# Transformer block: state-space/mLSTM mixer, feed-forward, sixteen-head attention, MLP

A Trainium2 kernel in Tile, and a series of changes to it. Each change is traced through the code, then its result is given.

The kernel runs a mixer, a feed-forward layer, attention and an MLP, with most operands split into a high and a low float32r part and each product formed from several matmuls. In `attn` the loop over `h` interleaves three generators: `softmax` builds the probabilities of one head in `p`, `mix` transposes those of an earlier head and multiplies them by the values in `po`, and `fill` supplies projections, gates and partial output products. `stacks` prepares queries and keys for two heads at a time, and `normed` normalises finished pairs from `oT` into `yh` and `yl` (or `xh` and `xl`), which the output products read. TensorE does the matmuls and transposes, ScalarE copies and exponentials, VectorE and GpSimd the elementwise work.

## The inputs

The reference program's inputs, by name, type and shape:

~~~text
x: float32 [1, 512, 1024]
meta_tokens: float32 [16, 1024]
g_mix_pre: float32 [1, 1024]
g_mix_post: float32 [1, 1024]
w_in: float32 [1, 1024, 4616]
b_gates: float32 [1, 8]
ssm_lambda_re: float32 [1, 32, 64]
ssm_lambda_im: float32 [1, 32, 64]
ssm_b_re: float32 [1, 32, 64, 16]
ssm_b_im: float32 [1, 32, 64, 16]
ssm_c_re: float32 [1, 32, 16, 64]
ssm_c_im: float32 [1, 32, 16, 64]
ssm_d: float32 [1, 32, 16]
ssm_log_dt: float32 [1, 32]
w_ssm_glu: float32 [1, 512, 512]
w_qk_conv: float32 [1, 4, 1024]
b_qk_conv: float32 [1, 1024]
g_head_norm: float32 [1, 512]
w_branch_ssm: float32 [1, 512, 1024]
w_branch_mlstm: float32 [1, 512, 1024]
w_out: float32 [1, 1024, 1024]
g_ffn_pre: float32 [1, 1024]
g_ffn_post: float32 [1, 1024]
w_ffn_gate: float32 [1, 1024, 2816]
w_ffn_up: float32 [1, 1024, 2816]
w_ffn_conv: float32 [1, 3, 2816]
b_ffn_conv: float32 [1, 2816]
w_ffn_down: float32 [1, 2816, 1024]
attn_norm_2: float32 [1, 1024]
w_in_2: float32 [1, 1024, 3462]
b_forget_2: float32 [1, 6]
q_gain_2: float32 [1, 16, 64]
k_gain_2: float32 [1, 16, 64]
out_gain_2: float32 [1, 1024]
w_out_2: float32 [1, 1024, 1024]
mlp_norm_2: float32 [1, 1024]
w_up_2: float32 [1, 1024, 4096]
w_down_2: float32 [1, 4096, 1024]
~~~

## The kernel

This version passes the check below. Parts that the changes do not touch are left out, as marked.

~~~python
import math
from contextlib import ExitStack
import numpy as np
import concourse.bass as bass
import concourse.tile as tile
from concourse import mybir
from concourse._compat import with_exitstack
F = mybir.dt.float32
R = mybir.dt.float32r
I32 = mybir.dt.int32
AF = mybir.ActivationFunctionType
OP = mybir.AluOpType
PSUM = bass.MemoryType.PSUM
D = 1024
L = 528
S = 512
HF = 258
EPS = 1e-6
NEG = -1e30
G, NP, GH, NCH = 32, 64, 16, 66
VEC = {}
_n = 0
# ... lines 23 to 30 left out
NVEC = _n
# ... lines 32 to 37 left out
    def cols(a):
        a = a.reshape(-1)
        return a.reshape(-1, 128).T
    vec = np.zeros((128, NVEC), f4)
    def put(name, a):
        b, e = VEC[name]
        vec[: a.shape[0], b : b + a.shape[1]] = a
# ... lines 45 to 67 left out
    def tiles(w):
        k, m = w.shape
        return w.reshape(k // 128, 128, m // 128, 128).transpose(2, 1, 0, 3).reshape(m // 128, 128, k)
# ... lines 71 to 88 left out
    def tok(w):
        return w.reshape(8, 128, 256).transpose(1, 0, 2).reshape(128, 2048)
# ... lines 91 to 107 left out
OUT_SHAPE = (8, 128, S)
class Core:
    def __init__(self, tc, ctx, I, O, dbg=False):
# ... lines 111 to 114 left out
        self.cp = ctx.enter_context(tc.tile_pool(name="const", bufs=1))
        self.wp = ctx.enter_context(tc.tile_pool(name="weights", bufs=2))
        self.xp = ctx.enter_context(tc.tile_pool(name="xn", bufs=1))
        self.sp = ctx.enter_context(tc.tile_pool(name="small", bufs=2))
        self.ones = self.cp.tile([128, 1], F, name="ones")
        nc.vector.memset(self.ones, 1.0)
        self.vec = self.cp.tile([128, NVEC], F, name="vec")
        nc.scalar.dma_start(self.vec, I["vec"])
        warm = self.cp.tile([128, 1], F, name="warm")
        nc.scalar.activation(warm, self.ones, AF.Square)
        self.idn = self.cp.tile([128, 128], F, name="idn")
# ... lines 126 to 128 left out
        self.m4 = self.cp.tile([128, 128], F, name="m4")
        self.mB = self.cp.tile([16, 128], F, name="mB")
# ... lines 131 to 134 left out
        self.xh = self.xp.tile([128, 8, L], R, name="xh")
        self.xl = self.xp.tile([128, 8, L], R, name="xl")
    def dump(self, name, hi, lo=None):
        if not self.dbg or "dbg_" + name not in self.O:
            return
        o = self.O["dbg_" + name]
        self.nc.sync.dma_start(o[0], hi.bitcast(F) if lo is not None else hi)
        if lo is not None:
            self.nc.sync.dma_start(o[1], lo.bitcast(F))
    def v(self, name, c=0, n=1, p=128):
        b = VEC[name][0]
        return self.vec[:p, b + c : b + c + n]
    def split_w(self, src, n, eng=None):
        nc = self.nc
        self.wi += 1
        wp = self.wpx if self.wpx is not None and self.wi % 2 else self.wp
        raw = self.wp.tile([128, 1024], F, name="wr", tag="wr", bufs=3)
        nc.sync.dma_start(raw[:, :n], src)
        hi = wp.tile([128, 1024], R, name="wh", tag="wh", bufs=2)
        nc.scalar.copy(hi[:, :n], raw[:, :n])
        lo = wp.tile([128, 1024], R, name="wl", tag="wl", bufs=2)
        (eng or nc.vector).tensor_sub(lo[:, :n], raw[:, :n], hi[:, :n].bitcast(F))
        return hi.rearrange("p (k m) -> p k m", m=128), lo.rearrange("p (k m) -> p k m", m=128)
    def mm3(self, outs, w, kt, xh, xl, first=True, last=True):
        hi, lo = w
        for k in range(kt):
            for t, (a, x) in enumerate(((hi, xh), (hi, xl), (lo, xh))):
                for p, o in enumerate(outs):
                    self.nc.tensor.matmul(o, a[:, k, :], x(k, p), start=first and k == 0 and t == 0,
                                          stop=last and k == kt - 1 and t == 2)
    def rsqrt(self, v, n, out=None):
        nc, sp = self.nc, self.sp
        i = sp.tile([128, n], I32, name="rs_i", tag=f"rs_i{n}")
        nc.vector.tensor_scalar(i, v.bitcast(I32), 1, None, op0=OP.logical_shift_right)
        nc.vector.tensor_scalar(i, i, -1, 0x5F3759DF, op0=OP.mult, op1=OP.add)
        h = sp.tile([128, n], F, name="rs_h", tag=f"rs_h{n}")
        nc.vector.tensor_scalar_mul(h, v, -0.5)
        y = i.bitcast(F)
        a = sp.tile([128, n], F, name="rs_a", tag=f"rs_a{n}")
        for it in range(3):
# ... lines 175 to 177 left out
            y2 = out if last and out is not None else sp.tile([128, n], F, name="rs_y", tag=f"rs_y{n}")
            nc.vector.scalar_tensor_tensor(y2, a, 1.5, y, op0=OP.add, op1=OP.mult)
            y = y2
        return y
    def tok_rstd(self, ps, acc, starts, scale=1.0 / D):
        nc, n = self.nc, len(starts)
        for i, a in enumerate(acc):
            self.tok_sum(ps, a, starts, i == 0, i == len(acc) - 1)
        return self.tok_finish(ps, n, scale)
    def tok_sum(self, ps, a, starts, first, last):
        for j, s in enumerate(starts):
            self.nc.tensor.matmul(ps[:, j : j + 1], a[:, s : s + 128], self.ones, start=first and j == 0,
                                  stop=last, skip_group_check=True)
    def tok_finish(self, ps, n, scale=1.0 / D):
        nc = self.nc
        v = self.sp.tile([128, n], F, name="ms", tag=f"ms{n}")
        nc.vector.tensor_scalar(v, ps[:, :n], scale, EPS, op0=OP.mult, op1=OP.add)
        return self.rsqrt(v, n)
    def bcast_cols(self, cols, placed):
        for j, o in placed:
            self.nc.tensor.transpose(o, cols[:, j : j + 1].to_broadcast([128, 128]), self.idn)
    def exp_small(self, x, n):
        nc, sp = self.nc, self.sp
        def t(nm, d=F):
            return sp.tile([128, n], d, name=nm, tag=f"{nm}{n}", bufs=1)
# ... lines 203 to 219 left out
HEADTOK = (14, 270)
def mixer(c):
    nc, tc, I = c.nc, c.tc, c.I
    V, A, P = nc.vector, nc.scalar, nc.gpsimd
    xh, xl = c.xh, c.xl
    with ExitStack() as ctx:
        mp = ctx.enter_context(tc.tile_pool(name="mix", bufs=1))
        pd, pm = c.pd, c.pm
        def dense_ps():
            return pd.tile([128, 2, 512], F, name="d", tag="d")
        def misc():
            return pm.tile([128, 512], F, name="m", tag="m")
        hp = ctx.enter_context(tc.tile_pool(name="heads", bufs=1))
        dr = ctx.enter_context(tc.tile_pool(name="restack", bufs=2, space=bass.MemoryType.DRAM))
        fctx = ctx.enter_context(ExitStack())
        fs = fctx.enter_context(tc.tile_pool(name="front", bufs=1))
        ssm = Ssm(c, hp, fs, misc, dr)
        with tc.tile_pool(name="xin", bufs=7, side="right") as xi:
            xts = []
            for k in range(8):
                xt = xi.tile([128, L], F, name="xt")
# ... lines 241 to 246 left out
            for k in range(8):
                sq = xi.tile([128, L], F, name="sq", tag="sq" if k % 4 else f"acc{k}", bufs=2 if k % 4 else 1)
# ... lines 249 to 254 left out
        rstd = mp.tile([128, L], F, name="rstd")
        rst2 = mp.tile([128, 2, HF], F, name="rst2")
# ... lines 257 to 263 left out
        rstd2v = rstd.rearrange("p (a b) -> p a b", a=2)
        def proj_full(idx, eng=None):
            w = c.split_w(I["w1"][idx], 1024, eng)
            ps = dense_ps()
            c.mm3([ps[:, 0, :264], ps[:, 1, :264]], w, 8,
                  lambda k, p: xh[:, k, 264 * p : 264 * p + 264], lambda k, p: xl[:, k, 264 * p : 264 * p + 264])
            return ps
        def proj_part(src, n=1024, a=None, b=None):
            w = c.split_w(src, n)
            ps = dense_ps()
            if a is None:
                fa = lambda k, p: xh[:, k, HEADTOK[p] : HEADTOK[p] + HF]
                fb = lambda k, p: xl[:, k, HEADTOK[p] : HEADTOK[p] + HF]
            else:
                fa, fb = (lambda k, p: a[:, k, p]), (lambda k, p: b[:, k, p])
            c.mm3([ps[:, 0, :HF], ps[:, 1, :HF]], w, n // 128, fa, fb)
            return ps
        fs2 = fctx.enter_context(tc.tile_pool(name="front2", bufs=1))
# ... lines 282 to 286 left out
        for m in range(4):
            ps = proj_full(m, P)
            u = fs2.tile([128, 8, NCH], F, name="u", tag="sa", bufs=2)
# ... lines 290 to 309 left out
        bp = bctx.enter_context(tc.tile_pool(name="yb", bufs=1))
        ybh = bp.tile([128, 4, 2, HF], R, name="ybh")
        ybl = bp.tile([128, 4, 2, HF], R, name="ybl")
        cctx = ctx.enter_context(ExitStack())
        ml.cp = cctx.enter_context(tc.tile_pool(name="core", bufs=1))
        ml.consts()
        yctx = ctx.enter_context(ExitStack())
        yp = yctx.enter_context(tc.tile_pool(name="ya", bufs=1, side="right"))
        ya = hp.tile([128, 2, 4, 2, HF], R, name="ya", tag="A17")
        yah, yal = ya[:, 0], ya[:, 1]
        mgh = hp.tile([128, 8, 2, HF], R, name="mgh", tag="B18")
        mgl = [None] * 8
        def glu():
# ... lines 323 to 329 left out
            for m in range(4):
                ps = proj_part(I["wglu"][m], 512, yah, yal)
                sg = yp.tile([128, 2, HF], F, name="sg", tag="sg", bufs=2)
# ... lines 333 to 342 left out
        def merge(m):
            sig = []
            for j in range(2):
                ps = proj_part(I["w1"][20 + 2 * m + j])
                sg = hp.tile([128, 2, HF], F, name=f"sg{j}", tag="sig", bufs=6)
# ... lines 348 to 356 left out
            mgl[m] = hp.tile([128, 2, HF], R, name="mgl", tag="qkv", bufs=8)
# ... lines 358 to 377 left out
        c.x1 = y = c.ctx.enter_context(tc.tile_pool(name="resid", bufs=1, side="right")).tile(
            [128, 8, 2, HF], F, name="x1")
        c.wpx = c.fctx.enter_context(tc.tile_pool(name="fweights", bufs=2, side="right"))
        op = ctx.enter_context(tc.tile_pool(name="merge", bufs=2))
# ... lines 382 to 391 left out
        for m in range(8):
            xr = op.tile([128, 2, HF], F, name="xr", tag="xr", bufs=4)
            for p in range(2):
                nc.sync.dma_start(xr[:, p], I["hT"][m][:, HEADTOK[p] : HEADTOK[p] + HF])
            t = op.tile([128, 2, HF], F, name="pt", tag="pt", bufs=2)
# ... lines 397 to 402 left out
        rr = c.xp.tile([128, 2, HF], F, name="ffn_rstd", tag="rrow")
# ... lines 404 to 410 left out
    return rr
def weave(gens, side=None, extra=()):
    n = len(gens) - len(extra)
    live, once = list(gens[:n]), list(gens[n:])
    while live or once:
        for g in list(live):
            if next(g, live) is live:
                live.remove(g)
        if side is not None:
            next(side, None)
        if once:
            next(once.pop(0))
class SumSq:
    def __init__(self, c, pool, n, count):
        self.c, self.pool, self.n, self.count, self.k = c, pool, n, count, 0
        self.parts = []
    def add(self, y, a=1):
        c = self.c
        if self.k == 0:
            sq = self.pool.tile([128, self.n], F, name="nacc", tag="nacc", bufs=1)
        else:
            sq = self.pool.tile([128, self.n], F, name="nsq", tag="nsq", bufs=2)
        c.nc.scalar.activation(sq if a == 1 else sq.rearrange("p (a b) -> p a b", a=a), y, AF.Square)
        if self.k in (0, self.count - 1):
            self.parts.append(sq)
        else:
            c.nc.gpsimd.tensor_add(self.parts[0], self.parts[0], sq)
        self.k += 1
class PostNorm(SumSq):
    def __init__(self, c, pool, n, count=8):
        super().__init__(c, pool, n, count)
    def finish(self, ps, outs, scale=1.0 / D):
        c = self.c
        n = self.n
        starts = (0, 128, 256, 384) if n == 512 else (0, 128, 256, 384, 388)
        cols = c.tok_rstd(ps, self.parts, starts, scale)
        if n == 512:
            c.bcast_cols(cols, [(j, outs[0][:, 128 * j : 128 * j + 128]) for j in range(4)])
        else:
            c.bcast_cols(cols, [(0, outs[0][:, 0:128]), (1, outs[0][:, 128:256]), (2, outs[0][:, 256:384])])
            c.bcast_cols(cols, [(j, outs[1][:, s - 256 : s - 128]) for j, s in ((2, 256), (3, 384), (4, 388))])
        return cols
class PreNorm(SumSq):
    def __init__(self, c, pool, n, g):
        super().__init__(c, pool, n, 8)
        self.g = g
    def split(self, k, x):
        c, n = self.c, self.n
        nc = c.nc
        h, l = (t[:, k, :n].rearrange("p (a b) -> p a b", a=2) for t in (c.xh, c.xl))
        nc.scalar.activation(h, x, AF.Copy, scale=c.v(self.g, k))
        nc.vector.scalar_tensor_tensor(l, x, c.v(self.g, k), h.bitcast(F), op0=OP.mult, op1=OP.subtract)
        self.add(x, 2)
    def finish(self, ps, starts):
        return self.c.tok_rstd(ps, self.parts, starts)
class Ssm:
    def __init__(self, c, pool, front, misc, dram):
        self.c, self.ss, self.misc, self.dr = c, front, misc, dram
        self.hp = pool
        ss = front
        self.rb = ss.tile([128, 2, G, GH], F, name="ssm_b", tag="t4", bufs=2)
        self.rc = ss.tile([128, 2, G, GH], F, name="ssm_c")
        self.CA = pool.tile([128, G, 9, GH], F, name="CA", tag="B18")
        self.X = pool.tile([128, NCH, 2, G], F, name="X", tag="A17")
        self.Yi = pool.tile([128, G, NCH], F, name="Yi")
        self.AR = pool.tile([128, 2, G], F, name="AR")
        self.AI = pool.tile([128, 2, G], F, name="AI")
        self.U, self.ws = {}, {}
    def pads(self):
        ss, dram = self.ss, self.dr
        z = ss.tile([GH, 896], F, name="z", tag="t4", bufs=2)
        self.c.nc.vector.memset(z, 0.0)
        self.kd = []
        for i in range(2):
            kd = dram.tile([GH, 1920], F, name="kd", tag=f"kd{i}", bufs=1)
            self.c.nc.scalar.dma_start(kd[:, :896], z)
            self.kd.append(kd)
    def load(self):
        nc, I = self.c.nc, self.c.I
        nc.sync.dma_start(self.rb.rearrange("p a g h -> p a (g h)"), I["ssm"][:, 0:2])
        nc.sync.dma_start(self.rc.rearrange("p a g h -> p a (g h)"), I["ssm"][:, 2:4])
    def t32(self, nm, n=G, dt=F):
        return self.ss.tile([128, n], dt, name=nm, tag=f"sm{n}", bufs=13)
    def coeffs(self):
        c, nc, ss = self.c, self.c.nc, self.ss
        V, A = nc.vector, nc.scalar
# ... lines 497 to 520 left out
        pr = ss.tile([128, 9, G], F, name="pr")
        pi = ss.tile([128, 9, G], F, name="pi")
# ... lines 523 to 526 left out
        for lo, n in ((1, 1), (2, 2), (4, 4)):
# ... lines 528 to 531 left out
            m1 = ss.tile([128, 4, G], F, name="m1", tag="cm", bufs=2)
# ... lines 533 to 535 left out
            m2 = ss.tile([128, 4, G], F, name="m2", tag="cm", bufs=2)
# ... lines 537 to 556 left out
        self.BB1 = ss.tile([128, G, GH], F, name="BB1")
        self.BB2 = ss.tile([128, G, GH], F, name="BB2")
        m3 = ss.tile([128, G, GH], F, name="m3", tag="m34")
        def bc(x):
            return x.unsqueeze(2).to_broadcast([128, G, GH])
# ... lines 562 to 564 left out
        m4 = ss.tile([128, G, GH], F, name="m4", tag="m34")
# ... lines 566 to 570 left out
        self.pis = ss.tile([128, 9, G], F, name="pis")
# ... lines 572 to 576 left out
    def powers(self):
        V = self.c.nc.vector
        t = self.fs2.tile([128, 2, 9, G], F, name="cpow", tag="ws", bufs=2)
        self.prs, self.pin = t[:, 0], t[:, 1]
        for o, x, a in ((self.prs, self.pr, self.c.v("sgn")), (self.pin, self.pi, -1.0)):
            V.tensor_scalar_mul(o.rearrange("p e g -> p (e g)"), x.rearrange("p e g -> p (e g)"), a)
    def table(self, eng, out, tmp, x1, x2, p1, p2, gs, e0, ne):
        n = 8
        shp = [128, n, ne, GH]
        def xb(x):
            return x[:, gs : gs + n].unsqueeze(2).to_broadcast(shp)
        def pb(p):
            return p[:, e0 : e0 + ne, gs : gs + n].rearrange("p e g -> p g e").unsqueeze(3).to_broadcast(shp)
        eng.tensor_tensor(tmp, xb(x2), pb(p2), op=OP.mult)
        eng.tensor_tensor(out, xb(x1), pb(p1), op=OP.mult)
        eng.tensor_tensor(out, out, tmp, op=OP.add)
    def prep(self, m, u, eng):
        c, nc, ss, misc = self.c, self.c.nc, self.ss, self.misc
        V, A, P = nc.vector, nc.scalar, nc.gpsimd
        gs = 8 * m
        U = self.U[m] = self.hp.tile([128, 8, NCH], F, name="U", tag="qkv", bufs=8)
        ud = self.dr.tile([8, 128, NCH], F, name="ud", tag="ud")
        nc.scalar.dma_start(ud.rearrange("r p c -> p r c"), u)
        nc.scalar.dma_start(U.rearrange("p g c -> p (g c)"), ud.rearrange("r (h g) c -> (r h) (g c)", g=8))
        wt = (ss.tile([128, 8, 8, GH], F, name="wt", tag="t4", bufs=2) if eng is V else
              self.fs2.tile([128, 8, 8, GH], F, name="wt", tag="tm", bufs=1))
        tmp = (ss if eng is V else self.fs2).tile([128, 8, 8, GH], F, name="tmp", tag="tt" if eng is V else "kt", bufs=1)
        self.table(eng, wt, tmp, self.BB1, self.BB2, self.pr, self.pis, gs, 0, 8)
        ws = self.fs2.tile([128, 8, 128], F, name="ws", tag="ws", bufs=2)
# ... lines 606 to 612 left out
    def inputs(self, m):
        c, nc, misc = self.c, self.c.nc, self.misc
        A = nc.scalar
# ... lines 616 to 622 left out
            def view(b, e):
                return ps[b:e, : 4 * NCH].rearrange("p (g c) -> p g c", c=NCH)
            def xv(b, e, s):
                return self.X[b:e, :, s, g0 : g0 + 4].rearrange("p c g -> p g c")
# ... lines 627 to 629 left out
    def ctable(self, m):
        tmp = self.ss.tile([128, 8, 9, GH], F, name="tmp", tag="t4", bufs=2)
        self.table(self.c.nc.vector, self.CA[:, 8 * m : 8 * m + 8], tmp, self.rc[:, 0], self.rc[:, 1], self.prs, self.pin,
                   8 * m, 0, 9)
    def kernel(self, m):
        c, nc, ss, misc = self.c, self.c.nc, self.ss, self.misc
        V, A, P = nc.vector, nc.scalar, nc.gpsimd
        gs = 8 * m
        U = self.U[m]
        ca = self.CA[:, gs : gs + 8]
        self.ctable(m)
        kt = self.fs2.tile([GH, 128, 8], F, name="kt", tag="kt", bufs=1)
# ... lines 642 to 648 left out
        dm = self.fs2.tile([GH, GH, 8], F, name="dm")
# ... lines 650 to 654 left out
        tm = self.fs2.tile([128, 128, 8], F, name="tm", tag="tm", bufs=1)
# ... lines 656 to 663 left out
    def recur(self):
        P, X = self.c.nc.gpsimd, self.X
        for k in range(1, NCH - 1):
            a = self.hp.tile([128, 2, G], F, name="ra", tag="ra", bufs=2)
            b = self.hp.tile([128, 2, G], F, name="rb", tag="rb", bufs=2)
            P.tensor_tensor(a, self.AR, X[:, k - 1], op=OP.mult)
            P.tensor_tensor(b, self.AI, X[:, k - 1, ::-1], op=OP.mult)
            P.tensor_tensor(a, a, X[:, k], op=OP.add)
            P.tensor_tensor(X[:, k], a, b, op=OP.add)
    def back(self, yp):
        c, nc, misc = self.c, self.c.nc, self.misc
        V, A = nc.vector, nc.scalar
        yas = yp.tile([128, 4, L], F, name="yas")
        for m in range(4):
            gs = 8 * m
            ys = yp.tile([128, 8, NCH], F, name="ys", tag="ys")
# ... lines 680 to 688 left out
            yt = yp.tile([128, 8, NCH], F, name="yt", tag="yt")
            yd = self.dr.tile([8, 128, NCH], F, name="yd", tag="ud")
# ... lines 691 to 696 left out
class Mlstm:
    TS = (0, 128, 256, 384, 400)
    SS = (0, 128, 256, 384, 512)
    PO = (0, 528, 928, 1200, 1344)
    def __init__(self, c, pool, misc, rstd, proj_full, proj_part, rst2):
        self.c, self.hd, self.misc, self.rstd, self.rst2 = c, pool, misc, rstd, rst2
        self.proj_full, self.proj_part = proj_full, proj_part
        self.ready = {}
    def gates(self, pg):
        c, nc, hd, misc = self.c, self.c.nc, self.hd, self.misc
        V, A, P = nc.vector, nc.scalar, nc.gpsimd
        raw = hd.tile([128, 8, 8], F, name="wgr")
        nc.scalar.dma_start(raw.rearrange("p k m -> p (k m)"), c.I["wg"])
        hi = c.wp.tile([128, 8, 128], R, name="wgh", tag="wh", bufs=2)
# ... lines 711 to 720 left out
        self.f = f = hd.tile([4, L], F, name="f", tag="h2", bufs=3)
        self.li = li = hd.tile([4, L], F, name="li", tag="qkv", bufs=8)
# ... lines 723 to 726 left out
    def rows(self, fs2):
        c, nc, hd, misc = self.c, self.c.nc, self.hd, self.misc
        V, A, P = nc.vector, nc.scalar, nc.gpsimd
        def row(nm):
            return hd.tile([4, L], F, name=nm, tag="h2", bufs=3)
        f, li = (fs2.tile([4, L], F, name=nm, tag="sa", bufs=2) for nm in ("f2", "li2"))
# ... lines 733 to 737 left out
        B = hd.tile([4, L], F, name="B", tag="qkv", bufs=8)
        V.tensor_tensor_scan(B, lf, lf, 0.0, op0=OP.add, op1=OP.bypass)
        V.tensor_sub(li, li, B)
        cm = hd.tile([4, L], F, name="cm")
# ... lines 742 to 752 left out
        self.Ac = hd.tile([128, 5, 4], F, name="Ac")
# ... lines 754 to 756 left out
        self.em = hd.tile([128, 5, 4], F, name="em")
        A.activation(self.em.rearrange("p i h -> p (i h)"), ps[:, 32:52], AF.Exp, scale=-1.0)
    def consts(self):
        c, nc, cp = self.c, self.c.nc, self.cp
        self.Vt = cp.tile([128, 5, 132], F, name="Vt")
        nc.vector.memset(self.Vt[:, :, 128:129], 1.0)
        self.m4, self.mB = c.m4, c.mB
    def conv(self, ps, ch, out):
        c, nc, hd = self.c, self.c.nc, self.hd
        V, A, P = nc.vector, nc.scalar, nc.gpsimd
        cv = hd.tile([128, 3 + L], F, name="cv", tag="h2", bufs=3)
# ... lines 768 to 770 left out
        y = hd.tile([128, L], F, name="cy", tag="h2", bufs=3)
# ... lines 772 to 775 left out
    def proj(self, h):
        c, nc, hd = self.c, self.c.nc, self.hd
        V, A = nc.vector, nc.scalar
        q = hd.tile([128, L], F, name="q", tag="qkv", bufs=8)
        self.conv(self.proj_full(4 + 4 * h), h, q)
        yield
        k = hd.tile([128, L], F, name="k", tag="qkv", bufs=8)
# ... lines 783 to 785 left out
        v = hd.tile([128, L], F, name="v", tag="qkv", bufs=8)
# ... lines 787 to 790 left out
        sg = hd.tile([128, 2, HF], F, name="so", tag="sig", bufs=6)
# ... lines 792 to 794 left out
    def core(self, h, ybh, ybl):
        c, nc, hd, cp, misc = self.c, self.c.nc, self.hd, self.cp, self.misc
        V, A = nc.vector, nc.scalar
# ... lines 798 to 805 left out
        nb = cp.tile([128, L], F, name="nb", tag="nb", bufs=1)
        nm = cp.tile([128, 640], F, name="nm", tag="nm", bufs=1)
# ... lines 808 to 817 left out
        Pt = cp.tile([128, 1472], F, name="Pt", tag="Pt", bufs=1)
        sc = 128.0 ** -0.5
        for i in range(5):
            s, t0 = self.SS[i], (128 * i if i < 4 else 400)
            n, w = min(128, L - s), L - t0
            d = cp.tile([128, L], F, name="dw", tag="dw", bufs=2)
# ... lines 824 to 843 left out
        msn = hd.tile([128, 5], F, name="msn", tag="c5", bufs=8)
        den = hd.tile([128, 5], F, name="den", tag="c5", bufs=8)
        hb = cp.tile([128, 5, 128], F, name="hb", tag="hb", bufs=1)
# ... lines 847 to 851 left out
        r = hd.tile([128, 5], F, name="rr", tag="c5", bufs=8)
# ... lines 853 to 855 left out
        w2 = hd.tile([128, 5], F, name="w2", tag="c5", bufs=8)
# ... lines 857 to 873 left out
def c_log_sigmoid(c, row, f, n):
    V, A = c.nc.vector, c.nc.scalar
    e, w = row("ls_e"), row("ls_w")
    V.scalar_tensor_tensor(e, f, -1.0, f, op0=OP.mult, op1=OP.min)
    A.activation(e, e, AF.Exp)
    V.tensor_scalar_add(w, e, 1.0)
    V.scalar_tensor_tensor(e, w, -1.0, e, op0=OP.add, op1=OP.subtract)
    A.activation(w, w, AF.Ln)
    V.tensor_sub(w, w, e)
    V.scalar_tensor_tensor(e, f, 0.0, w, op0=OP.min, op1=OP.subtract)
    return e
def res(c, m):
    return c.x1[:, m, :, 2:HF]
def res_update(c, pool, m, y, g, rs, pre):
    V = c.nc.vector
    t = pool.tile([128, S], F, name="ru", tag="ru", bufs=2)
    if g is None:
        V.tensor_add(res(c, m), res(c, m), y.rearrange("p (a b) -> p a b", a=2))
    else:
        V.scalar_tensor_tensor(t, y, c.v(g, m), rs, op0=OP.mult, op1=OP.mult)
        c.nc.gpsimd.tensor_add(res(c, m), res(c, m), t.rearrange("p (a b) -> p a b", a=2))
    if pre is not None:
        pre.split(m, res(c, m))
def ffn(c, rr):
    nc, tc, I = c.nc, c.tc, c.I
    V, A, P = nc.vector, nc.scalar, nc.gpsimd
    xh, xl = c.xh, c.xl
    with ExitStack() as ctx:
        fp = ctx.enter_context(tc.tile_pool(name="ffn", bufs=2))
        pd, pm = c.pd, c.pm
        ah = fp.tile([128, 11, S], R, name="ah", bufs=1)
        al = fp.tile([128, 11, S], R, name="al", bufs=1)
        y = fp.tile([128, 8, S], F, name="fy", bufs=1)
        post = PostNorm(c, fp, S)
        def half(x):
            return lambda k, p: x[:, k, HF * p : HF * p + HF]
        def inner(x):
            return lambda k, p: x[:, k, : 2 * HF].rearrange("p (a b) -> p a b", a=2)[:, :, 2:]
        for ch in range(2):
            for j in range(11):
                f = 11 * ch + j
                w = c.split_w(I["wgu"][f, 0], 1024)
                ps = pd.tile([128, 2, 512], F, name="fg", tag="d")
                c.mm3([ps[:, 0, :HF], ps[:, 1, :HF]], w, 8, half(xh), half(xl))
                gs = fp.tile([128, 2, HF], F, name="gs")
                V.tensor_mul(gs, ps[:, :, :HF], rr)
                a = fp.tile([128, 2, 256], F, name="ga")
# ... lines 921 to 926 left out
                ps = pm.tile([128, 512], F, name="fm", tag="m")
                c.mm3([ps.rearrange("p (a b) -> p a b", a=2)], w, 8, inner(xh), inner(xl))
                t = fp.tile([128, 2, 256], F, name="gt")
# ... lines 930 to 934 left out
            for m in range(8):
                ps = pm.tile([128, 512], F, name="fm", tag="m")
                for k0, kn in ((0, 8), (8, 3)):
                    w = c.split_w(I["wd1"][ch, m][:, 128 * k0 : 128 * (k0 + kn)], 128 * kn)
                    c.mm3([ps], w, kn, lambda k, p: ah[:, k0 + k], lambda k, p: al[:, k0 + k],
                          first=k0 == 0, last=k0 == 8)
                if ch == 0:
                    A.copy(y[:, m], ps)
                else:
                    V.tensor_add(y[:, m], y[:, m], ps)
                    post.add(y[:, m])
        rs = pm.tile([128, 512], F, name="fm", tag="m")
        post.finish(pm.tile([128, 512], F, name="fm", tag="m"), [rs])
        pre = PreNorm(c, fp, S, "attn_norm")
        for m in range(8):
            res_update(c, fp, m, y[:, m], "g_ffn_post", rs, pre)
        cols = pre.finish(pm.tile([128, 512], F, name="fm", tag="m"), (0, 128, 256, 384))
        keep_rstd(c, cols, pm.tile([128, 512], F, name="fm", tag="m"))
        c.dump("x1", c.x1[:, :, :, 2:])
def keep_rstd(c, cols, ps):
    V, A = c.nc.vector, c.nc.scalar
    c.rcol = c.cp.tile([128, 4], F, name="rcol")
    c.rcol2 = c.cp.tile([128, 4], F, name="rcol2")
    V.tensor_copy(c.rcol, cols)
    V.tensor_mul(c.rcol2, cols, cols)
    c.rrow = c.xp.tile([128, S], F, name="rrow", tag="rrow")
    c.bcast_cols(cols, [(j, ps[:, 128 * j : 128 * j + 128]) for j in range(4)])
    A.copy(c.rrow, ps)
def attn(c):
    nc, tc, I = c.nc, c.tc, c.I
    V, A, P = nc.vector, nc.scalar, nc.gpsimd
    xh, xl = c.xh, c.xl
    with ExitStack() as ctx:
        ap = ctx.enter_context(tc.tile_pool(name="attn", bufs=2))
        pd = ctx.enter_context(tc.tile_pool(name="apd", bufs=3, space=PSUM))
        po_ = ctx.enter_context(tc.tile_pool(name="apo", bufs=1, space=PSUM))
        pm = ctx.enter_context(tc.tile_pool(name="apm", bufs=2, space=PSUM))
        def dense():
            return pd.tile([128, 512], F, name="ad", tag="ad")
        def scores():
            return pm.tile([128, 512], F, name="as", tag="as", bufs=2)
        def turned():
            return pm.tile([128, 512], F, name="at", tag="at", bufs=2)
        oT = ap.tile([128, 8, S], F, name="oT", bufs=1)
        yh = ap.tile([128, 5, S], R, name="yh", bufs=1)
        yl = ap.tile([128, 5, S], R, name="yl", bufs=1)
        identb = ap.tile([128, 128], mybir.dt.bfloat16, name="identb", bufs=1)
        V.tensor_copy(identb, c.idn)
        maskb = ap.tile([128, 128], mybir.dt.bfloat16, name="maskb", bufs=1)
# ... lines 984 to 986 left out
        qg8 = ap.tile([128, 8], F, name="qg8", bufs=1)
        V.tensor_scalar_mul(qg8, c.v("q_gain", 0, 8), 0.125)
        dr = ctx.enter_context(tc.tile_pool(name="cumrow", bufs=1, space=bass.MemoryType.DRAM))
        def tokproj(src, pss):
            for kk in range(2):
                hi, lo = (x.rearrange("p k m -> p (k m)").rearrange("p (k m) -> p k m", m=256)
                          for x in c.split_w(src[:, 1024 * kk : 1024 * kk + 1024], 1024))
                for k4 in range(4):
                    k = 4 * kk + k4
                    for tt in range(4):
                        o = pss[tt // 2][:, 256 * (tt % 2) : 256 * (tt % 2) + 256]
                        for i, (x, w) in enumerate(((xh, hi), (xl, hi), (xh, lo))):
                            nc.tensor.matmul(o, x[:, k, 128 * tt : 128 * tt + 128], w[:, k4],
                                             start=k == 0 and i == 0 and tt % 2 == 0,
                                             stop=k == 7 and i == 2, skip_group_check=True)
                    if k < 7:
                        yield
        vs, qn = {}, {}
        def values(ch):
            pss = [dense(), dense()]
            yield from tokproj(I["wqkv"][ch, 2], pss)
            vh = ap.tile([128, 4, 256], R, name="vh", tag="vh", bufs=2)
            vl = ap.tile([128, 4, 256], R, name="vl", tag="vl", bufs=2)
            for tt in range(4):
                p = pss[tt // 2][:, 256 * (tt % 2) : 256 * (tt % 2) + 256]
                A.activation(vh[:, tt], p, AF.Copy, scale=c.rcol[:, tt : tt + 1])
                V.scalar_tensor_tensor(vl[:, tt], p, c.rcol[:, tt : tt + 1], vh[:, tt].bitcast(F),
                                       op0=OP.mult, op1=OP.subtract)
            vs[ch] = vh, vl
            yield
        def qk(ch, s):
            pss = [dense(), dense()]
            yield from tokproj(I["wqkv"][ch, s], pss)
            ms = c.sp.tile([128, 16], F, name="qms", tag="qms")
            o = ap.tile([128, 4, 256], F, name="qn", tag="qn", bufs=3)
            for b in range(2):
                A.copy(o[:, 2 * b : 2 * b + 2].rearrange("p a b -> p (a b)"), pss[b])
                sq = ap.tile([128, 8, 64], F, name="sq", tag="sq", bufs=1)
                ov = o[:, 2 * b : 2 * b + 2].rearrange("p t (h d) -> p (t h) d", d=64)
                P.tensor_mul(sq, ov, ov)
                V.tensor_reduce(ms[:, 8 * b : 8 * b + 8], sq, axis=mybir.AxisListType.X, op=OP.add)
            w = c.sp.tile([128, 16], F, name="qw", tag="qw")
            V.tensor_mul(w.rearrange("p (t h) -> p t h", h=4), ms.rearrange("p (t h) -> p t h", h=4),
                         c.rcol2.unsqueeze(2).to_broadcast([128, 4, 4]))
            V.tensor_scalar(w, w, 1.0 / 64, EPS, op0=OP.mult, op1=OP.add)
            r = c.rsqrt(w, 16)
            V.tensor_mul(ms.rearrange("p (t h) -> p t h", h=4), r.rearrange("p (t h) -> p t h", h=4),
                         c.rcol.unsqueeze(2).to_broadcast([128, 4, 4]))
            for b in range(2):
                ov = o[:, 2 * b : 2 * b + 2].rearrange("p t (h d) -> p (t h) d", d=64)
                V.tensor_mul(ov, ov, ms[:, 8 * b : 8 * b + 8].unsqueeze(2).to_broadcast([128, 8, 64]))
            qn[ch, s] = o
            yield
        st = {}
        def stacks(pair):
            ch, pr = divmod(pair, 2)
            pq, pk = turned(), turned()
            for s, dst in ((0, pq), (1, pk)):
                for tt in range(4):
                    nc.tensor.transpose(dst[:, 128 * tt : 128 * tt + 128],
                                        qn[ch, s][:, tt, 128 * pr : 128 * pr + 128], c.idn)
            for e in range(2):
                me, ot = (slice(0, 64), slice(64, 128)) if e == 0 else (slice(64, 128), slice(0, 64))
                qs = ap.tile([128, S], R, name="qs", tag="qs", bufs=3)
                kh = ap.tile([128, S], R, name="kh", tag="kh", bufs=3)
                kl = ap.tile([128, S], R, name="kl", tag="kl", bufs=3)
                b = VEC["k_gain"][0] + pair
                g = c.vec[me, b : b + 1]
                A.activation(kh[me], pk[me], AF.Copy, scale=g)
                V.scalar_tensor_tensor(kl[me], pk[me], g, kh[me].bitcast(F), op0=OP.mult, op1=OP.subtract)
                nc.scalar.dma_start(kh[ot].bitcast(F), kh[me].bitcast(F))
                nc.scalar.dma_start(kl[ot].bitcast(F), kl[me].bitcast(F))
                g = qg8[me, pair : pair + 1]
                A.activation(qs[me], pq[me], AF.Copy, scale=g)
                V.scalar_tensor_tensor(qs[ot], pq[me], g, qs[me].bitcast(F), op0=OP.mult, op1=OP.subtract)
                st[2 * pair + e] = qs, kh, kl
        off = (0, 128, 384, 768)
        prob = {}
        def softmax(h):
            qs, kh, kl = st.pop(h)
            fox = 4 <= h < 10
            tab = ap.tile([128, S], F, name="tab", tag="tab", bufs=3)
            if fox:
                nc.sync.dma_start(tab, ncum[h - 4 : h - 3].to_broadcast([128, S]))
            else:
                nc.sync.dma_start(tab, I["tab"][h if h < 4 else h - 6])
            p = ap.tile([128, 1280], F, name="p", tag="p", bufs=2)
            mx = c.sp.tile([128, 4], F, name="mx", tag="mx")
            den = c.sp.tile([128, 4], F, name="den", tag="dn")
            for i in range(4):
                n = 128 * (i + 1)
                ps = scores()
                q = qs[:, 128 * i : n]
                nc.tensor.matmul(ps[:, :n], q, kh[:, :n], start=True, stop=False)
                if fox:
                    nc.tensor.matmul(ps[:, 128 * i : n], identb, maskb, start=False, stop=False,
                                     skip_group_check=True)
                nc.tensor.matmul(ps[:, :n], q, kl[:, :n], start=False, stop=True)
                t = tab[:, :n] if fox else tab[:, 384 - 128 * i :]
                V.tensor_tensor_reduce(out=p[:, off[i] : off[i] + n], in0=ps[:, :n], in1=t, scale=1.0, scalar=-3e38,
                                       op0=OP.add, op1=OP.max, accum_out=mx[:, i : i + 1])
                yield
            V.tensor_scalar_mul(mx, mx, -1.0)
            for i in range(4):
                pi = p[:, off[i] : off[i] + 128 * (i + 1)]
                A.activation(pi, pi, AF.Exp, bias=mx[:, i : i + 1], accum_out=den[:, i : i + 1])
            V.reciprocal(den, den)
            for i in range(4):
                pi = p[:, off[i] : off[i] + 128 * (i + 1)]
                P.tensor_scalar(pi, pi, den[:, i : i + 1], 1.0, op0=OP.mult, op1=OP.mult)
            prob[h] = p
            yield
        def mix(h):
            p = prob.pop(h)
            po = po_.tile([128, 512], F, name="ao", tag="ao")
            pair, e = divmod(h, 2)
            vh, vl = vs[h // 4]
            s = slice(128 * (pair % 2), 128 * (pair % 2) + 128)
            for j in range(4):
                pt = turned()
                n = 512 - 128 * j
                for i in range(j, 4):
                    nc.tensor.transpose(pt[:, 128 * (i - j) : 128 * (i - j) + 128],
                                        p[:, off[i] + 128 * j : off[i] + 128 * j + 128], c.idn)
                ph = ap.tile([128, S], R, name="ph", tag="ph" if j else "ph0", bufs=2 if j else 1)
                pl = ap.tile([128, S], R, name="pl", tag="pl", bufs=2)
                A.copy(ph[:, :n], pt[:, :n])
                V.tensor_sub(pl[:, :n], pt[:, :n], ph[:, :n].bitcast(F))
                yield
                o = po[:, 128 * j :]
                a, b = vh[:, j, s], vl[:, j, s]
                nc.tensor.matmul(o, a, ph[:, :n], start=j == 0, stop=False, skip_group_check=True)
                nc.tensor.matmul(o, a, pl[:, :n], start=False, stop=False, skip_group_check=True)
                if j:
                    nc.tensor.matmul(o, b, ph[:, :n], start=False, stop=False, skip_group_check=True)
                else:
                    last = (o, b, ph)
            nc.tensor.matmul(*last, start=False, stop=True, skip_group_check=True)
            r = slice(64 * e, 64 * e + 64)
            A.copy(oT[r, pair], po[r])
            yield
        def normed(b, n, oh, ol):
            post = PostNorm(c, ap, S, n)
            for j in range(n):
                post.add(oT[:, b + j])
            rs = turned()
            post.finish(turned(), [rs], 1.0 / (128 * n))
            for j in range(n):
                m = b + j
                V.scalar_tensor_tensor(oT[:, m], oT[:, m], c.v("out_gain", m), rs, op0=OP.mult, op1=OP.mult)
                if b == 2:
                    P.tensor_mul(oT[:, m], oT[:, m], sig[j])
                A.copy(oh[:, m, :S], oT[:, m])
                V.tensor_sub(ol[:, m, :S], oT[:, m], oh[:, m, :S].bitcast(F))
        sig = {}
        def slices(ps, w, kt, a, b, step):
            hi, lo = w
            for k in range(kt):
                for t, (x, y) in enumerate(((hi, a), (hi, b), (lo, a))):
                    nc.tensor.matmul(ps, x[:, k], y[:, k, :S], start=k == 0 and t == 0, stop=k == kt - 1 and t == 2)
                if k % step == step - 1 and k < kt - 1:
                    yield
        def gate(m):
            ps = dense()
            yield from slices(ps, c.split_w(I["wgf"][m], 1024), 8, xh, xl, 2)
            sg = ap.tile([128, S], F, name="sgf", tag="sgf", bufs=3)
            V.tensor_mul(sg, ps, c.rrow)
            A.activation(sg, sg, AF.Sigmoid)
            sig[m] = sg
            yield
        def out_part(m):
            ps = dense()
            yield from slices(ps, c.split_w(I["wo2"][m][:, :640], 640), 5, yh, yl, 2)
            V.tensor_add(res(c, m), res(c, m), ps.rearrange("p (a b) -> p a b", a=2))
            yield
        def forget():
            raw = ap.tile([128, 8, 6], F, name="wfr", bufs=1)
            nc.scalar.dma_start(raw.rearrange("p k m -> p (k m)"), I["wf"])
            hi = c.wp.tile([128, 8, 128], R, name="wfh", tag="wh", bufs=2)
# ... lines 1166 to 1172 left out
            def row(nm):
                return ap.tile([6, S], F, name=nm, tag="sgf", bufs=3)
# ... lines 1175 to 1180 left out
            cum = row("cum")
            V.tensor_tensor_scan(cum, lf, lf, 0.0, op0=OP.add, op1=OP.bypass)
            V.tensor_scalar_mul(cum, cum, -1.0)
            d = dr.tile([6, S], F, name="ncum")
# ... lines 1185 to 1190 left out
        def fillers():
            for ch in range(1, 4):
                yield from qk(ch, 0)
                yield from qk(ch, 1)
                yield from values(ch)
            for m in range(3):
                yield from gate(m)
            for m in range(8):
                yield from out_part(m)
        fill = fillers()
        def run(g):
            if g is not None:
                next(g, None)
        stacks(0)
        for h in range(17):
            sm = softmax(h) if h < 16 else None
            mx = mix(h - 1) if h else None
            for step in range(6):
                if step < 5:
                    run(sm)
                run(mx)
                if h < 16:
                    run(fill)
            if h % 2 and h < 15:
                stacks((h + 1) // 2)
            if h == 5:
                normed(0, 2, yh, yl)
            if h == 13:
                normed(2, 3, yh, yl)
        normed(5, 3, xh, xl)
        for _ in fill:
            pass
        pre = PreNorm(c, ap, S, "mlp_norm")
        for m in range(8):
            w = c.split_w(I["wo2"][m][:, 640:], 384)
            ps = dense()
            c.mm3([ps], w, 3, lambda k, p: xh[:, 5 + k, :S], lambda k, p: xl[:, 5 + k, :S])
# ... lines 1228 to 1235 left out
def mlp(c):
    nc, tc, I = c.nc, c.tc, c.I
    V, A, P = nc.vector, nc.scalar, nc.gpsimd
    xh, xl = c.xh, c.xl
    with ExitStack() as ctx:
        fp = ctx.enter_context(tc.tile_pool(name="mlp", bufs=3))
        c.wpx = ctx.enter_context(tc.tile_pool(name="mweights", bufs=2))
        pds = [ctx.enter_context(tc.tile_pool(name=f"mpd{i}", bufs=4, space=PSUM)) for i in range(2)]
        count = iter(range(1000))
        def dense():
            i = next(count)
            return pds[i % 2 if i > 3 else 0].tile([128, 512], F, name="mp", tag="mp")
        ah = fp.tile([128, 16, S], R, name="mah", bufs=1)
        al = fp.tile([128, 16, S], R, name="mal", bufs=1)
        for ch in range(2):
            for j in range(16):
                w = c.split_w(I["wup"][16 * ch + j], 1024)
                ps = dense()
                c.mm3([ps], w, 8, lambda k, p: xh[:, k, :S], lambda k, p: xl[:, k, :S])
                t = fp.tile([128, S], F, name="mt")
                V.scalar_tensor_tensor(t, ps, 0.0, c.rrow, op0=OP.max, op1=OP.mult)
                A.activation(t, t, AF.Square)
                A.copy(ah[:, j], t)
                V.tensor_sub(al[:, j], t, ah[:, j].bitcast(F))
            for m in range(8):
# ... lines 1261 to 1268 left out
                else:
                    t = fp.tile([128, 2, 256], F, name="mo")
# ... lines 1271 to 1273 left out
def build(ctx, tc, I, O, dbg=False, stages=3):
    c = Core(tc, ctx, I, O, dbg)
    with ExitStack() as c.fctx:
        c.pd = c.fctx.enter_context(tc.tile_pool(name="pd", bufs=2, space=PSUM))
        c.pm = c.fctx.enter_context(tc.tile_pool(name="pm", bufs=4, space=PSUM))
# ... lines 1279 to 1287 left out
def kernel(**inputs):
    import concourse.bacc as bacc
    from concourse.bass_utils import run_bass_kernel_spmd
    arrays = layout(inputs)
    nc = bacc.Bacc("TRN2", target_bir_lowering=False, num_devices=1)
    I = {k: nc.dram_tensor(f"in_{k}_dram", v.shape, F, kind="ExternalInput").ap() for k, v in arrays.items()}
    O = {"out": nc.dram_tensor("out_0_dram", OUT_SHAPE, F, kind="ExternalOutput").ap()}
    with tile.TileContext(nc, schedule_with_timeline_sim=True) as tc:
        build(tc, I, O)
    r = run_bass_kernel_spmd(nc, [{f"in_{k}_dram": v for k, v in arrays.items()}], core_ids=[0])
    got = r.results[0]["out_0_dram"]
    return np.ascontiguousarray(got.reshape(D, S).T)[None]
~~~

## The check

Each version is built for the chip and then run in the instruction-level simulator with its race detector on. The run must end, and the outputs must be finite and agree with the reference within bounds. A version can fail by a data race (a PSUM bank conflict among them), a semaphore race, a deadlock, NaN or inf, wrong values, a read of memory that it has not written, or a refusal by the build. The simulator fills memory that was never written with NaN and refuses most reads of bytes that still belong to an earlier tile. Tile gives a tile its slot at its first write; tiles of one tag take their slots in the order in which the code first writes them, while other ready work may be reordered; a deadlock over slots is found when the kernel is built.

## Change 1, to the kernel above

~~~diff
--- before.py
+++ after.py
@@ -1108,8 +1108,8 @@
                 for i in range(j, 4):
                     nc.tensor.transpose(pt[:, 128 * (i - j) : 128 * (i - j) + 128],
                                         p[:, off[i] + 128 * j : off[i] + 128 * j + 128], c.idn)
-                ph = ap.tile([128, S], R, name="ph", tag="ph" if j else "ph0", bufs=2 if j else 1)
-                pl = ap.tile([128, S], R, name="pl", tag="pl", bufs=2)
+                ph = ap.tile([128, S], R, name="ph", tag="ph", bufs=2)
+                pl = ap.tile([128, S], R, name="pl", tag="pl" if j else "pl0", bufs=2 if j else 1)
                 A.copy(ph[:, :n], pt[:, :n])
                 V.tensor_sub(pl[:, :n], pt[:, :n], ph[:, :n].bitcast(F))
                 yield
~~~

The change gives every `ph` in `mix` the two-buffer tag "ph" and moves the separate one-buffer tag for `j == 0` to `pl`, as "pl0". Two things are to be checked: whether the `j == 0` `ph` held in `last` keeps its slot while the later `ph` tiles still obtain theirs, and whether "pl0" is free again when the next head first writes it.

`A.copy(ph[:, :n], pt[:, :n])` first writes a "ph" tile four times per head, now with `bufs=2`. The `j == 0` tile takes one slot and keeps it through `j` = 1, 2, 3, because `nc.tensor.matmul(*last, start=False, stop=True, skip_group_check=True)` reads it after the loop. The `j == 1` tile takes the other slot; its reads, the `V.tensor_sub` and the matmuls with `a` and `b`, stand before the `A.copy` of `j == 2`. Slots come from the free ones, not by turn, so `j == 2` and then `j == 3` reuse that second slot, and none of the matmuls that free it waits for `last`. The next head's first `ph` is written after `last` in the code.

"pl0" is written once per head, by `V.tensor_sub` at `j == 0`, and read once, by the matmul with `pl[:, :n]` of the same pass. `last` holds `ph`, not `pl`. The next writer is the next head, so the single slot is free by then. The space is unchanged: 2 + 1 + 2 tiles of `[128, S]`.

Verdict: it passes the check.

Result: the version passed the check.

## Change 2, on top of change 1

~~~diff
--- before.py
+++ after.py
@@ -975,7 +975,7 @@
             return pm.tile([128, 512], F, name="as", tag="as", bufs=2)
         def turned():
             return pm.tile([128, 512], F, name="at", tag="at", bufs=2)
-        oT = ap.tile([128, 8, S], F, name="oT", bufs=1)
+        oT = {}
         yh = ap.tile([128, 5, S], R, name="yh", bufs=1)
         yl = ap.tile([128, 5, S], R, name="yl", bufs=1)
         identb = ap.tile([128, 128], mybir.dt.bfloat16, name="identb", bufs=1)
@@ -1005,14 +1005,13 @@
         def values(ch):
             pss = [dense(), dense()]
             yield from tokproj(I["wqkv"][ch, 2], pss)
-            vh = ap.tile([128, 4, 256], R, name="vh", tag="vh", bufs=2)
-            vl = ap.tile([128, 4, 256], R, name="vl", tag="vl", bufs=2)
+            vv = ap.tile([128, 4, 4, 2, 64], R, name="vv", tag="vv", bufs=2)
             for tt in range(4):
-                p = pss[tt // 2][:, 256 * (tt % 2) : 256 * (tt % 2) + 256]
-                A.activation(vh[:, tt], p, AF.Copy, scale=c.rcol[:, tt : tt + 1])
-                V.scalar_tensor_tensor(vl[:, tt], p, c.rcol[:, tt : tt + 1], vh[:, tt].bitcast(F),
+                p = pss[tt // 2][:, 256 * (tt % 2) : 256 * (tt % 2) + 256].rearrange("p (h d) -> p h d", d=64)
+                A.activation(vv[:, tt, :, 0], p, AF.Copy, scale=c.rcol[:, tt : tt + 1])
+                V.scalar_tensor_tensor(vv[:, tt, :, 1], p, c.rcol[:, tt : tt + 1], vv[:, tt, :, 0].bitcast(F),
                                        op0=OP.mult, op1=OP.subtract)
-            vs[ch] = vh, vl
+            vs[ch] = vv
             yield
         def qk(ch, s):
             pss = [dense(), dense()]
@@ -1070,7 +1069,7 @@
                 nc.sync.dma_start(tab, ncum[h - 4 : h - 3].to_broadcast([128, S]))
             else:
                 nc.sync.dma_start(tab, I["tab"][h if h < 4 else h - 6])
-            p = ap.tile([128, 1280], F, name="p", tag="p", bufs=2)
+            p = ap.tile([128, 1280], F, name="p", tag="p", bufs=3)
             mx = c.sp.tile([128, 4], F, name="mx", tag="mx")
             den = c.sp.tile([128, 4], F, name="den", tag="dn")
             for i in range(4):
@@ -1100,8 +1099,7 @@
             p = prob.pop(h)
             po = po_.tile([128, 512], F, name="ao", tag="ao")
             pair, e = divmod(h, 2)
-            vh, vl = vs[h // 4]
-            s = slice(128 * (pair % 2), 128 * (pair % 2) + 128)
+            vv = vs[h // 4]
             for j in range(4):
                 pt = turned()
                 n = 512 - 128 * j
@@ -1113,31 +1111,34 @@
                 A.copy(ph[:, :n], pt[:, :n])
                 V.tensor_sub(pl[:, :n], pt[:, :n], ph[:, :n].bitcast(F))
                 yield
-                o = po[:, 128 * j :]
-                a, b = vh[:, j, s], vl[:, j, s]
+                o, a = po[:, 128 * j :], vv[:, j, h % 4].rearrange("p a d -> p (a d)")
                 nc.tensor.matmul(o, a, ph[:, :n], start=j == 0, stop=False, skip_group_check=True)
-                nc.tensor.matmul(o, a, pl[:, :n], start=False, stop=False, skip_group_check=True)
                 if j:
-                    nc.tensor.matmul(o, b, ph[:, :n], start=False, stop=False, skip_group_check=True)
+                    nc.tensor.matmul(o, a, pl[:, :n], start=False, stop=False, skip_group_check=True)
                 else:
-                    last = (o, b, ph)
+                    last = (o, a, pl)
             nc.tensor.matmul(*last, start=False, stop=True, skip_group_check=True)
-            r = slice(64 * e, 64 * e + 64)
-            A.copy(oT[r, pair], po[r])
+            r, f = (slice(64 * x, 64 * x + 64) for x in (e, 1 - e))
+            t = ap.tile([128, S], F, name="osum", tag="nsq", bufs=2)
+            A.copy(t[r], po[f])
+            if e == 0:
+                oT[pair] = ap.tile([128, S], F, name="oT", tag="oT", bufs=5)
+            V.tensor_add(oT[pair][r], po[r], t[r])
             yield
         def normed(b, n, oh, ol):
             post = PostNorm(c, ap, S, n)
             for j in range(n):
-                post.add(oT[:, b + j])
+                post.add(oT[b + j])
             rs = turned()
             post.finish(turned(), [rs], 1.0 / (128 * n))
             for j in range(n):
                 m = b + j
-                V.scalar_tensor_tensor(oT[:, m], oT[:, m], c.v("out_gain", m), rs, op0=OP.mult, op1=OP.mult)
+                o = oT.pop(m)
+                V.scalar_tensor_tensor(o, o, c.v("out_gain", m), rs, op0=OP.mult, op1=OP.mult)
                 if b == 2:
-                    P.tensor_mul(oT[:, m], oT[:, m], sig[j])
-                A.copy(oh[:, m, :S], oT[:, m])
-                V.tensor_sub(ol[:, m, :S], oT[:, m], oh[:, m, :S].bitcast(F))
+                    P.tensor_mul(o, o, sig[j])
+                A.copy(oh[:, m, :S], o)
+                V.tensor_sub(ol[:, m, :S], o, oh[:, m, :S].bitcast(F))
         sig = {}
         def slices(ps, w, kt, a, b, step):
             hi, lo = w
~~~

The change packs the value halves into `vv`, adds the two halves of `po` through `osum`, makes `oT` per-pair tiles, and gives `p` three buffers. Two things are to be checked: whether the halves of `po` sum to the full head output on the partitions `r`, and whether the five "oT" slots cover every pair live until `normed` pops it.

The stationary operand `vv[:, j, h % 4]` has 128 columns: 64 of the high part, then 64 of the low part, of one head. Each `j` multiplies it by `ph` and by `pl`, with `last` bringing `pl` for `j == 0`; that tile keeps the one "pl0" slot until then, and the next head is the next to write it. So `po[0:64]` holds the high product and `po[64:128]` the low one. `A.copy(t[r], po[f])` brings the other half onto `r`, and `V.tensor_add(oT[pair][r], po[r], t[r])` adds the two, for `e` 0 or 1 alike. That add has one PSUM input, the most that the Trainium skill's PSUM page allows VectorE. Columns `64 * (h % 4)` are the ones that the old slice `s` with rows `r` selected.

`mix(h - 1)` makes `oT[pair]` at `e == 0`. At the end of `h == 5` pairs 0, 1 and 2 exist and `normed` pops two. At the end of `h == 13`, `mix(12)` has opened pair 6, so pairs 2 to 6 are live: five tiles in five slots. `normed(2, 3, yh, yl)` then frees three, and pair 7 first appears at `h == 15`. The tag "nsq" has `bufs=2` in both of its uses.

Verdict: it passes the check.

Result: the version passed the check.

## Change 3, on top of change 2

~~~diff
--- before.py
+++ after.py
@@ -1203,21 +1203,23 @@
             if g is not None:
                 next(g, None)
         stacks(0)
-        for h in range(17):
+        lag, done = 2, 0
+        for h in range(16 + lag):
             sm = softmax(h) if h < 16 else None
-            mx = mix(h - 1) if h else None
+            mx = mix(h - lag) if h >= lag else None
             for step in range(6):
                 if step < 5:
                     run(sm)
                 run(mx)
-                if h < 16:
+                while done < 5.8 * (h + (step + 1) / 6):
                     run(fill)
+                    done += 1
+                    if done == 84:
+                        normed(2, 3, yh, yl)
             if h % 2 and h < 15:
                 stacks((h + 1) // 2)
-            if h == 5:
+            if h == 3 + lag:
                 normed(0, 2, yh, yl)
-            if h == 13:
-                normed(2, 3, yh, yl)
         normed(5, 3, xh, xl)
         for _ in fill:
             pass
~~~

The change runs `mix` two heads behind `softmax`, paces `fill` at 5.8 steps per head, and calls `normed(2, 3, yh, yl)` when `done` reaches 84. Two things are to be checked: whether at that count `sig` is complete and no `out_part` has read `yh` or `yl`, and whether the "at" slots can be released in order with `normed` traced inside a `mix`.

`fill` takes 3 chunks of 24 `next` calls, then 3 gates of four: the third gate sets `sig[2]` just before the yield of call 84. Call 85 opens `out_part(0)`, the first reader of `yh` and `yl`. `done` rises by one per call, so the test `done == 84` holds exactly once, right after that call. It falls at `h == 14`, `step == 1`, where 5.8 × 14.33 = 83.1 exceeds 83. `mix(9)` ended at `h == 11`, so pairs 2, 3 and 4 are whole; pair 5 is the only other live "oT" tile. Slices 0 and 1 of `yh` were written at `h == 5`.

At that point `mix(12)` has yielded in `j == 1`, after `A.copy` and `V.tensor_sub`, the only readers of its `pt`. No "at" tile is therefore waiting for a later read. `normed` takes both slots, for the sums and for `rs`, and needs only `oT`, `sig` and constants, nothing that `mix(12)` has yet to do. Its reads of `rs` precede the `pt` of `j == 2` in the code, so that tile gets its slot. The slower pace has still made 24, 47 and 70 calls by the ends of `h` = 3, 7 and 11, where `stacks` needs 16, 40 and 64, and the three "p" buffers hold heads `h`, `h - 1` and `h - 2`.

Verdict: it passes the check.

Result: the version passed the check.

## Change 4, on top of change 2

~~~diff
--- before.py
+++ after.py
@@ -1203,9 +1203,10 @@
             if g is not None:
                 next(g, None)
         stacks(0)
-        for h in range(17):
+        lag = 2
+        for h in range(16 + lag):
             sm = softmax(h) if h < 16 else None
-            mx = mix(h - 1) if h else None
+            mx = mix(h - lag) if h >= lag else None
             for step in range(6):
                 if step < 5:
                     run(sm)
@@ -1214,9 +1215,9 @@
                     run(fill)
             if h % 2 and h < 15:
                 stacks((h + 1) // 2)
-            if h == 5:
+            if h == 4 + lag:
                 normed(0, 2, yh, yl)
-            if h == 13:
+            if h == 12 + lag:
                 normed(2, 3, yh, yl)
         normed(5, 3, xh, xl)
         for _ in fill:
~~~

The change runs `mix` two heads behind `softmax` and moves the two in-loop `normed` calls to `h == 6` and `h == 14`, leaving the pace of `fill` as it was. Two things are to be checked: whether the five "oT" slots cover the pairs live until each `normed`, and whether `normed` writes every slice of `yh` and `yl` before `out_part` reads it.

`mix(h - 2)` finishes inside iteration `h`. At the end of `h == 6` pairs 0 and 1 are whole and pair 2 is open, three tiles, and `normed` pops two. At the end of `h == 14`, `mix(12)` has opened pair 6, so pairs 2 to 6 fill exactly five "oT" slots, and `normed` pops three before pair 7 appears at `h == 16`. This place holds.

`fill` still gets six calls per iteration, 84 by the end of `h == 13`. Those are 72 for the three chunks and 12 for the gates, so `out_part(0)` begins with call 85, at `h == 14`, `step == 0`. That call reads `yh[:, 0]` and `yh[:, 1]`, written at `h == 6`. Call 86, at `step == 1`, reads `yh[:, 2, :S]` for `k == 2`. Its only writer is `normed(2, 3, yh, yl)`, now traced after all six steps of `h == 14`. The tile took its slot at `h == 6`, but slices 2 to 4 have not been written and hold whatever was there before. The matmul reads them unwritten; a chip would add stale data to the residual.

Verdict: it reads memory that it has not written, or goes out of bounds.

Result: the version read memory that it had not written, or went out of bounds.

~~~text
RuntimeError: Attempt to read data for sbuf tensor yh_8295 (id: 990) accessed memory that's potentially conflicting with
  - ah_5210 (line 904, id: 652)
~~~
